# A change to a kernel

A Trainium2 kernel in Tile. Each change is traced through the code before it is run; then its result is given, and at the end why.

## The inputs

From the reference program:

~~~python
D_MODEL = 2048
BATCH = 1
SEQ = 256
DEPTH = 2
GRID_W = 64
CTX_LEN = 256
EPS = 1e-6
NA_HEADS = 8
NA_HEAD_DIM = 128
WIN_R = 8
WIN_C = 16
MLA_HEADS = 8
MLA_Q_RANK = 512
MLA_KV_RANK = 512
MLA_NOPE_DIM = 128
MLA_ROPE_DIM = 64
MLA_V_DIM = 128
MLA_SCALE = (MLA_NOPE_DIM + MLA_ROPE_DIM) ** -0.5
Q_BLOCK = 128
ROPE_BASE = 10000.0
DN_QK_HEADS = 16
DN_V_HEADS = 32
DN_K_DIM = 128
DN_V_DIM = 128
CONV_K = 5
CHUNK = 64
NA_WIDTH = NA_HEADS * NA_HEAD_DIM
MLA_WIDTH = MLA_HEADS * MLA_V_DIM
AB_MIX_WIDTH = NA_WIDTH + MLA_WIDTH
AB_SPLITS = (NA_WIDTH, NA_WIDTH, NA_WIDTH, MLA_Q_RANK, MLA_KV_RANK, MLA_ROPE_DIM, AB_MIX_WIDTH)
AB_IN_WIDTH = sum(AB_SPLITS)
DN_QK_WIDTH = DN_QK_HEADS * DN_K_DIM
DN_MIX_WIDTH = DN_V_HEADS * DN_V_DIM
DN_CONV_WIDTH = 2 * DN_QK_WIDTH + DN_MIX_WIDTH
DN_SPLITS = (DN_CONV_WIDTH, DN_MIX_WIDTH, 2 * DN_V_HEADS, 2 * DN_V_HEADS)
DN_IN_WIDTH = sum(DN_SPLITS)
F32 = jnp.float32
kernel_name = 'hybrid_na_mla_gdn_prefix_trunk'
def setup_inputs(seed: int = 0) -> dict:
    key = jax.random.key(seed)
    ks = iter(jax.random.split(key, 32))
    nrm = lambda shape, scale: jax.random.normal(next(ks), shape, F32) * scale
    ne, no = (DEPTH + 1) // 2, DEPTH // 2
    d = D_MODEL
    dt = jnp.exp(jax.random.uniform(next(ks), (no, 2, DN_V_HEADS), F32, minval=float(np.log(1e-3)), maxval=float(np.log(1e-1))))
    return {
        'x': nrm((BATCH, SEQ, d), 1.0),
        'c': nrm((BATCH, d), 1.0),
        'ctx': nrm((BATCH, CTX_LEN, d), 1.0),
        'c_ctx': nrm((d,), 1.0),
        'ab_w_mod': nrm((ne, d, 3 * d), d ** -0.5),
        'ab_b_mod': nrm((ne, 3 * d), 0.02),
        'ab_norm': 1.0 + nrm((ne, d), 0.1),
        'ab_w_in': nrm((ne, d, AB_IN_WIDTH), d ** -0.5),
        'ab_rpb': nrm((ne, NA_HEADS, 2 * WIN_R - 1, 2 * WIN_C - 1), 0.5),
        'ab_q_norm': 1.0 + nrm((ne, MLA_Q_RANK), 0.1),
        'ab_w_qb': nrm((ne, MLA_Q_RANK, MLA_HEADS * (MLA_NOPE_DIM + MLA_ROPE_DIM)), MLA_Q_RANK ** -0.5),
        'ab_kv_norm': 1.0 + nrm((ne, MLA_KV_RANK), 0.1),
        'ab_w_kvb': nrm((ne, MLA_KV_RANK, MLA_HEADS * (MLA_NOPE_DIM + MLA_V_DIM)), MLA_KV_RANK ** -0.5),
        'ab_w_out': nrm((ne, AB_MIX_WIDTH, d), AB_MIX_WIDTH ** -0.5),
        'dn_w_mod': nrm((no, d, 3 * d), d ** -0.5),
        'dn_b_mod': nrm((no, 3 * d), 0.02),
        'dn_norm': 1.0 + nrm((no, d), 0.1),
        'dn_w_in': nrm((no, d, DN_IN_WIDTH), d ** -0.5),
        'dn_conv': nrm((no, CONV_K, DN_CONV_WIDTH), CONV_K ** -0.5),
        'dn_a_log': jnp.log(jax.random.uniform(next(ks), (no, 2, DN_V_HEADS), F32, minval=1.0, maxval=16.0)),
        'dn_dt_bias': dt + jnp.log(-jnp.expm1(-dt)),
        'dn_o_norm': 1.0 + nrm((no, DN_V_DIM), 0.1),
        'dn_w_out': nrm((no, DN_MIX_WIDTH, d), DN_MIX_WIDTH ** -0.5),
        'final_norm': 1.0 + nrm((d,), 0.1),
    }
def setup_inputs(seed=0):
    import zlib
    import numpy as np
    out = dict(_drawn_inputs(seed))
    spreads = {}
    factors = {'ab_b_mod': 3.918,
     'ab_q_norm': 8.0,
     'ab_kv_norm': 4.017,
     'ab_rpb': 3.858,
     'dn_b_mod': 4.105}
    for name, (base, spread) in spreads.items():
        noise = np.random.default_rng([zlib.crc32(name.encode()), seed]).standard_normal(out[name].shape)
        drawn = base * np.exp(spread * noise) if base else spread * noise
        out[name] = __import__('jax').numpy.asarray(drawn.astype(out[name].dtype))
    for name, factor in factors.items():
        out[name] = (out[name] * factor).astype(out[name].dtype)
    return out
~~~

## The kernel

This version passes the check below. Parts that the changes do not touch are left out, as marked.

~~~python
import math
from contextlib import ExitStack, nullcontext
import concourse.bass as bass
import concourse.tile as tile
from concourse import mybir
from concourse._compat import with_exitstack
F32 = mybir.dt.float32
F32R = mybir.dt.float32r
AF = mybir.ActivationFunctionType
ALU = mybir.AluOpType
AX = mybir.AxisListType
PSUM = bass.MemoryType.PSUM
# ... lines 13 to 15 left out
T = 512
EPS = 1e-6
NA_SCALE = 128 ** -0.5
MLA_SCALE = 192 ** -0.5
NEG = -1.0e30
@with_exitstack
def trunk_kernel(ctx: ExitStack, tc: tile.TileContext, g):
    nc = tc.nc
    V, A, PE, P = nc.vector, nc.scalar, nc.tensor, nc.gpsimd
    const = ctx.enter_context(tc.tile_pool(name="const", bufs=1))
    wp = ctx.enter_context(tc.tile_pool(name="wp", bufs=2))
# ... lines 27 to 31 left out
    def scratch(name, shape):
        return dram.tile(shape, F32, name=name, tag=name)
    def cst(name, shape, src=None):
# ... lines 35 to 39 left out
    ident = cst("ident", [128, 128], g["ident"])
    ones = cst("ones", [128, 128])
# ... lines 42 to 55 left out
    def load_raw(src, n=1024):
# ... lines 57 to 59 left out
    def split(raw, m=1024):
        hi = wp.tile([128, 1024], F32R, name="whi", tag="whi", bufs=3)
        lo = wp.tile([128, 1024], F32R, name="wlo", tag="wlo", bufs=3)
# ... lines 63 to 65 left out
    def load_split(src, n=2048):
        return [split(load_raw(src[:, c:min(n, c + 1024)], min(1024, n - c)), min(1024, n - c))
                for c in range(0, n, 1024)]
    def dense(ps, w, off, kt, xh, xl, k0=0, sl=slice(0, T), first=True, last=True):
# ... lines 70 to 77 left out
    def dense2(ps, w, off, kt, x, k0=0, first=True, last=True):
# ... lines 79 to 98 left out
    def adaln(l, ps, pm, tp, order, bufs=3, after=None):
        wm, bmod, gain = ((g["ab_wm"], ab_bmod, ab_gain), (g["dn_wm"], dn_bmod, dn_gain))[l]
        for f0, n in order:
            ch, m = f0 // 4, 128 * n
            pmod = ps.tile([128, 512], F32, name="pmod", tag=pm[0], bufs=1)
            for kg in range(4):
                src = wm[ch, kg].rearrange("p (q c) -> p q c", q=4)[:, :, f0 % 4 * 128:f0 % 4 * 128 + m]
# ... lines 106 to 129 left out
            if 16 <= f0 < 32:
                f = slice(f0 - 16, f0 - 16 + n)
                V.tensor_scalar(Am[l][:, f, :], md, 1.0, None, op0=ALU.add)
                V.tensor_tensor(Am[l][:, f, :], Am[l][:, f, :], gain[:, f].unsqueeze(2).broadcast_to([128, n, 2]),
                                op=ALU.mult)
            yield
    def adaln_lanes(l, ps, pm, tp, chunks, after=None):
        wm, bmod, gain = ((g["ab_wm"], ab_bmod, ab_gain), (g["dn_wm"], dn_bmod, dn_gain))[l]
        for ch in chunks:
            acc = tp.tile([128, 2, 512], F32, name="lacc", tag="lacc", bufs=1)
            for kg in range(4):
                for i in range(2):
                    raw = tp.tile([128, 2, 512], F32, name="mraw", tag="mraw", bufs=3)
                    with tc.issue_after(after) if after else nullcontext():
                        nc.sync.dma_start(raw, wm[ch, kg].rearrange("p (q c) -> p q c", q=4)[:, 2 * i:2 * i + 2])
                    for q in range(2):
                        k = 4 * kg + 2 * i + q
                        for s in range(2):
                            if k == 0:
                                V.tensor_scalar(acc[:, s], raw[:, q], cond[:, k, s:s + 1], None, op0=ALU.mult)
                            else:
                                V.scalar_tensor_tensor(acc[:, s], raw[:, q], cond[:, k, s:s + 1], acc[:, s],
                                                       op0=ALU.mult, op1=ALU.add)
# ... lines 153 to 155 left out
            for j in range(4):
                for s in range(2):
                    PE.matmul(pt[:, j, s:s + 1], acc[:, s, j * 128:j * 128 + 128], ones[:, 0:1], start=True, stop=True)
            f = slice(4 * ch, 4 * ch + 4)
            md = mods[l][:, f]
            V.tensor_tensor(md, pt, bmod[:, f].unsqueeze(2).broadcast_to([128, 4, 2]), op=ALU.add)
            if 4 <= ch < 8:
                f = slice(4 * ch - 16, 4 * ch - 12)
                V.tensor_scalar(Am[l][:, f], md, 1.0, None, op0=ALU.add)
                V.tensor_tensor(Am[l][:, f], Am[l][:, f], gain[:, f].unsqueeze(2).broadcast_to([128, 4, 2]), op=ALU.mult)
# ... lines 166 to 170 left out
    def rstd_bcast(squares, nb, dim, ps, tag, tp, sq_tag="sq"):
        ss = ps.tile([128, 4], F32, name="ss", tag=tag, bufs=1)
        for tb in range(nb):
            for i, t in enumerate(squares[tb]):
                PE.matmul(ss[:, tb:tb + 1], t, ones[:, 0:1], start=i == 0, stop=i == len(squares[tb]) - 1)
        ms = tp.tile([128, 4], F32, name="ms", tag="ms")
        V.tensor_scalar(ms[:, :nb], ss[:, :nb], 1.0 / dim, EPS, op0=ALU.mult, op1=ALU.add)
        rs = tp.tile([128, 4], F32, name="rs", tag="rs")
        P.tensor_tensor(rs[:, :nb], ms[:, :nb], half[:, :nb], op=ALU.pow)
        dg = tp.tile([128, 4, 128], F32, name="dg", tag=sq_tag)
        rb = ps.tile([128, 512], F32, name="rb", tag=tag, bufs=1)
        for tb in range(nb):
            V.tensor_scalar(dg[:, tb], ident, rs[:, tb:tb + 1], None, op0=ALU.mult)
            PE.matmul(rb[:, tb * 128:(tb + 1) * 128], ones, dg[:, tb], start=True, stop=True)
# ... lines 185 to 187 left out
    def add_squares(acc, srcs, first, tp, n=T, sq_tag="sq", last=False):
# ... lines 189 to 195 left out
    def modulate(l, src, rb, hh, hl, tp, ks=range(KT)):
        for k in ks:
            h = tp.tile([128, T], F32, name="mh", tag="mh", bufs=3)
            for s in range(2):
                sl = slice(s * S, (s + 1) * S)
                shift = mods[l][:, k, s:s + 1]
                V.scalar_tensor_tensor(h[:, sl], src(k, s), Am[l][:, k, s:s + 1], rb[:, sl], op0=ALU.mult, op1=ALU.mult)
                A.activation(hh[:, k, sl], h[:, sl], AF.Identity, bias=shift)
                if k % 3 == 2:
                    V.scalar_tensor_tensor(hl[:, k, sl], h[:, sl], shift, hh[:, k, sl].bitcast(F32),
                                           op0=ALU.add, op1=ALU.subtract)
                else:
                    A.activation(h[:, sl], h[:, sl], AF.Identity, bias=shift)
            if k % 3 != 2:
                P.tensor_tensor(hl[:, k], h, hh[:, k].bitcast(F32), op=ALU.subtract)
# ... lines 211 to 214 left out
    x1d = scratch("x1d", [128, KT, S])
# ... lines 216 to 222 left out
    with tc.tile_pool(name="s0", bufs=2) as tp, tc.tile_pool(name="s0p", bufs=1, space=PSUM) as ps:
# ... lines 224 to 226 left out
        for j in range(0, KT, 4):
            for x, src in xs:
                nc.sync.dma_start(x[:, j:j + 4], src[:, j:j + 4])
        xq = tp.tile([128, 6, 4, S], F32, name="xq", tag="zs", bufs=1)
        sums = [xq[:, 0], xq[:, 1]]
        for j in range(0, KT, 4):
            for i, (x, _) in enumerate(xs):
                sq = xq[:, i if j == 0 else 2 + (j // 2 + i) % 4]
                A.activation(sq, x[:, j:j + 4], AF.Square)
                if j > 0:
                    V.tensor_tensor(sums[i], sums[i], sq, op=ALU.add)
        for t in sums:
            V.tensor_tensor(t[:, 0:2], t[:, 0:2], t[:, 2:4], op=ALU.add)
            V.tensor_tensor(t[:, 0], t[:, 0], t[:, 1], op=ALU.add)
        rb = rstd_bcast([b for t in sums for b in blocks_of(t[:, 0], n=S)], 4, D, ps, "pz3", tp)
# ... lines 242 to 255 left out
        for j, (k0, n) in enumerate(GROUPS):
            ahead = mods_of(j + 1) if j < end else iter(())
            for i in range(0, NS, 2):
# ... lines 259 to 262 left out
                for e in range(2):
                    if not own and j == 0:
                        A.copy(zs[:, i + e - NP], p[e])
# ... lines 266 to 275 left out
    with tc.tile_pool(name="ab", bufs=2, reuse_waits="tile") as tp, \
            tc.tile_pool(name="abp", bufs=2, space=PSUM, reuse_waits="tile") as ps:
        u, last_mm = NS, None
        mr = tc.alloc_tile_pool(name="mr", bufs=2)
        def later(pool, parts, after=None):
            for l, chunks, lanes in parts:
                if lanes:
                    yield from adaln_lanes(l, ps, "pm", pool, chunks, after)
                else:
                    yield from adaln(l, ps, ("pm", "pm"), pool, [(4 * ch, 4) for ch in chunks], after=after)
        ahead, pace = later(mr, ((0, range(8, 12), 1), (1, (0, 1), 1))), 1
        def unit(xh, xl, src=None):
            nonlocal u, last_mm
            if src is None:
                src = wab[u]
                u += 1
            p = mm_tile()
            for c in range(0, 2048, 1024):
                last_mm = dense(p, load_split(src[:, c:c + 1024], 1024), 0, 8, xh, xl, k0=c // 128, first=c == 0, last=c > 0)
# ... lines 295 to 300 left out
        def parts(src, name, n=T, scale=1.0, pool=None, bufs=1):
            t = (pool or tp).tile([128, 2, n], F32R, name=name, tag=name, bufs=bufs)
            both(t[:, 0], t[:, 1], src, scale)
            return t
        def both(hi, lo, src, scale=1.0):
            if scale == 1.0:
                A.copy(hi, src)
                V.tensor_tensor(lo, src, hi.bitcast(F32), op=ALU.subtract)
            else:
                A.mul(hi, src, scale)
                V.scalar_tensor_tensor(lo, src, scale, hi.bitcast(F32), op0=ALU.mult, op1=ALU.subtract)
        def product(ps, a, b, first, last):
            for i, (x, y) in enumerate(((0, 0), (0, 1), (1, 0))):
                PE.matmul(ps, a(x), b(y), start=first and i == 0, stop=last and i == 2)
        def attend(qT, kT, vT, h, bias=None, rope=None):
            pv = ps.tile([128, 4, 128], F32, name="pv", tag="tr", bufs=TR)
            for b in range(4):
                PE.transpose(pv[:, b], vT[:, b * 128:(b + 1) * 128], ident)
            vt = parts(pv.rearrange("p b d -> p (b d)"), "vt")
            po = ps.tile([128, T], F32, name="po", tag="st", bufs=1)
            for s in range(2):
                nk = 4 if s == 0 else 2
                c0 = 0 if s == 0 else S
                N = nk * 128
                PT = tp.tile([128, 2, 4, S], F32R, name="PT", tag="PT", bufs=1)
                for qb in range(2):
                    q0 = s * S + qb * 128
                    sp = ps.tile([128, T], F32, name="sp", tag="sp")
                    product(sp[:, :N], lambda i: qT[:, i, q0:q0 + 128], lambda i: kT[:, i, c0:T], True, rope is None)
                    if rope is not None:
                        qr, kr = rope
                        product(sp[:, :N], lambda i: qr[i][:, q0:q0 + 128], lambda i: kr[i][:, c0:T], False, True)
                    if s == 0 and bias is not None:
                        V.tensor_tensor(sp[:, :S], sp[:, :S], bias[:, qb], op=ALU.add)
                    mx = tp.tile([128, 1], F32, name="mx", tag="mx")
                    V.tensor_reduce(mx, sp[:, :N], axis=AX.X, op=ALU.max, negate=True)
                    pr = tp.tile([128, T], F32, name="pr", tag="pr")
                    sm = tp.tile([128, 1], F32, name="sm", tag="sm")
                    A.activation(pr[:, :N], sp[:, :N], AF.Exp, bias=mx, accum_out=sm)
                    rc = tp.tile([128, 1], F32, name="rc", tag="rc")
                    V.reciprocal(rc, sm)
                    V.tensor_scalar(pr[:, :N], pr[:, :N], rc, None, op0=ALU.mult)
                    pt = ps.tile([128, 4, 128], F32, name="pt", tag="tr", bufs=TR)
                    for b in range(nk):
                        PE.transpose(pt[:, b], pr[:, b * 128:(b + 1) * 128], ident)
                    qs = slice(qb * 128, (qb + 1) * 128)
                    both(PT[:, 0, :nk, qs], PT[:, 1, :nk, qs], pt[:, :nk])
                for b in range(nk):
                    c = (b if s == 0 else 2 + b) * 128
                    product(po[:, s * S:(s + 1) * S], lambda i: vt[:, i, c:c + 128], lambda i: PT[:, i, b],
                            b == 0, b == nk - 1)
                V.tensor_tensor(go[s][:, h], po[:, s * S:(s + 1) * S], go[s][:, h], op=ALU.mult)
        def keep(p, name):
            t = tp.tile([128, T], F32, name=name, tag=name, bufs=1)
            A.copy(t, p)
            return t
        def na_head(h):
            bias = tp.tile([128, 2, S], F32, name="bias", tag="bias")
            nc.sync.dma_start(bias, g["rpb"][h])
            qT = parts(unit(hh, hl), "qT", scale=NA_SCALE)
# ... lines 361 to 363 left out
        for h in range(7):
            attend(*na_head(h))
# ... lines 366 to 372 left out
        for i in range(2):
            qacc = rbl2[:, i]
            for j in range(4 * i, 4 * i + 4):
                A.copy(craw[:, j], unit(hh, hl))
                sq = add_squares(qacc, (craw[:, j],), j == 4 * i, tp, last=j == 4 * i + 3)
            rb = rstd_bcast(blocks_of(qacc, sq), 4, 512, ps, "pm", tp)
            V.tensor_copy(qacc, rb)
            rbl.append(qacc)
        krp = unit(hh, hl)
# ... lines 382 to 388 stand in the diff
            else:
                A.mul(out, p, scale)
            pp = ps.tile([128, S], F32, name="pp", tag="tr", bufs=TR)
            PE.matmul(pp, perm, out[:, :S], start=True, stop=True)
            t = tp.tile([128, S], F32, name="rtmp", tag="mtmp")
# ... lines 394 to 402 stand in the diff
        for i, gain in enumerate((q_gain, kv_gain)):
            for k in range(4):
                j = 4 * i + k
                V.scalar_tensor_tensor(craw[:, j], craw[:, j], gain[:, k:k + 1], rbl[i], op0=ALU.mult, op1=ALU.mult)
                A.copy(ch[:, j], craw[:, j])
                V.tensor_tensor(ch[:, 8 + j], craw[:, j], ch[:, j].bitcast(F32), op=ALU.subtract)
# ... lines 409 to 420 stand in the diff
            for j, (k0, name, sc) in enumerate(((0, "qT", MLA_SCALE), (4, "kT", 1.0), (4, "vT", 1.0))):
# ... lines 422 to 430 stand in the diff
        gx = parts_tile("gx")
        gh, gl = gx[:, 0], gx[:, 1]
        for k in range(KT):
            for s in range(2):
                sl = slice(s * S, (s + 1) * S)
                A.copy(gh[:, k, sl], go[s][:, k])
                V.tensor_tensor(gl[:, k, sl], go[s][:, k], gh[:, k, sl].bitcast(F32), op=ALU.subtract)
        x1 = [abx.tile([128, KT, S], F32, name="x1A", tag="xA"), abx.tile([128, KT, S], F32, name="x1B", tag="xB")]
        qacc = tp.tile([128, T], F32, name="qacc", tag="rope", bufs=1)
        for j in range(KT):
# ... lines 441 to 446 left out
            for s in range(2):
                sl = slice(s * S, (s + 1) * S)
                V.scalar_tensor_tensor(x1[s][:, j], p[:, sl], mods[0][:, 32 + j, s:s + 1], xr[:, sl],
                                       op0=ALU.mult, op1=ALU.add)
# ... lines 451 to 458 left out
        modulate(1, lambda k, s: x1[s][:, k], rb, hh, hl, tp)
        steps(ahead)
        mr.release()
    abx.release()
    dnp = ctx.enter_context(tc.tile_pool(name="dnp", bufs=1, reuse_waits="tile"))
    def dcst(name, shape, src=None):
        t = dnp.tile(shape, F32, name=name, tag=name)
# ... lines 466 to 473 stand in the diff
    egm = dcst("egm", [128, 2, 128])
    eglb = dcst("eglb", [128, 2, 2, 128])
    DW = g["dn_w"]
    U_BA, U_K, U_Q, U_Z, U_V = 0, 1, 17, 33, 65
    spk = [scratch(f"spk{i}", [128, 768]) for i in range(16)]
    spt = [scratch(f"spt{i}", [128, 1024]) for i in range(16)]
# ... lines 480 to 485 stand in the diff
        n = sl.stop - sl.start
        dense(p[:, :n], w, 0, KT, hh, hl, sl=sl)
        return p[:, :n]
    turn = {}
    def alt(name, shape):
        turn[name] = 1 - turn.get(name, 1)
        return vp.tile(shape, F32, name=name, tag=f"{name}{turn[name]}", bufs=1)
    def conv_begin(p, ch, out, x):
        x = x[:, :p.shape[-1]]
        A.copy(x, p)
        A.activation(out, p, AF.Copy, scale=taps[:, ch, 2:3])
        return x
    def conv_taps(x, ch, out, which):
        p3 = x.rearrange("p (s t) -> p s t", t=S)
        o3 = out.rearrange("p (s t) -> p s t", t=S)
        for t in which:
            d = t - 2
            i0, i1 = max(0, -d), S - max(0, d)
            V.scalar_tensor_tensor(o3[:, :, i0:i1], p3[:, :, i0 + d:i1 + d], taps[:, ch, t:t + 1], o3[:, :, i0:i1],
                                   op0=ALU.mult, op1=ALU.add)
    def pair(t):
        return slice(0, 4, 3) if t == 0 else slice(1, 3)
    def tile_act(dst, src, func, halves):
        for st in range(dst.shape[-1] // 128):
            d, c = dst[:, st * 128:(st + 1) * 128], src[:, st // 2 * S:st // 2 * S + S]
# ... lines 511 to 516 left out
    def by_pair(dst, src):
        A.copy(dst.rearrange("p s (h b i) -> p s b h i", h=2, b=2), src.rearrange("p s (b h i) -> p s b h i", b=2, h=2))
    def by_chunk(dst, src):
        for b in range(2):
            for h in range(2):
                nc.sync.dma_start(dst[64 * h + 32 * b:64 * h + 32 * b + 32], src[quad(b, h)])
    def quad(b, h):
        q = 2 * b + h
        return slice(32 * q, 32 * q + 32)
    FULL, XS = slice(0, T), slice(0, S)
    vp = ctx.enter_context(tc.tile_pool(name="vp", bufs=2, reuse_waits="tile"))
    def conv_silu(u, sl, ch, halves):
        return conv_of(dunit(u, sl), ch, halves)
    def conv_of(p, ch, halves):
        n = p.shape[-1]
        acc = vp.tile([128, T], F32, name="acc", tag="acc")[:, :n]
        conv_taps(conv_begin(p, ch, acc, alt("cin", [128, T])), ch, acc, (1, 3, 0, 4))
# ... lines 534 to 537 left out
    def project(u, p):
        for i in range(p.shape[-1] // 128):
            x = x_of[u].rearrange("p (c i) -> p c i", c=4)[:, pair(i % 2)]
            V.scalar_tensor_tensor(x, p[:, i * 128:i * 128 + 128].rearrange("p (h i) -> p h i", h=2),
                                   mods[1][:, 32 + u, 0:1], x, op0=ALU.mult, op1=ALU.add)
    with tc.tile_pool(name="dn", bufs=2, reuse_waits="tile") as tp, \
            tc.tile_pool(name="dnps", bufs=2, space=PSUM, reuse_waits="tile") as ps:
        gst = tp.tile([128, 2, 16, 4, 2], F32, name="gst", tag="QKm", bufs=1)
        km = tp.tile([128, 1024], F32, name="km", tag="kq0", bufs=1)
        bst = km[:, 0:256].rearrange("p (u a k s h) -> p u a k s h", u=8, a=2, k=2, s=4)
# ... lines 548 to 557 stand in the diff
        t2 = tp.tile([128, T], F32, name="t2", tag="rhs")
        nea = tp.tile([128, 1], F32, name="nea", tag="nea", bufs=1)
        hi = slice(64, 128)
        A.activation(bg[:64], p[:64], AF.Sigmoid)
        A.activation(t1[hi], p[hi], AF.Identity, bias=ad[hi, 1:2])
        A.activation(t2[hi], t1[hi], AF.Abs)
        A.activation(t2[hi], t2[hi], AF.Exp, scale=-1.0)
        A.activation(t2[hi], t2[hi], AF.Ln, bias=1.0)
        V.scalar_tensor_tensor(t1[hi], t1[hi], 0.0, t2[hi], op0=ALU.max, op1=ALU.add)
        A.activation(nea[hi], ad[hi, 0:1], AF.Exp)
        V.tensor_scalar(bg[hi], t1[hi], nea[hi], -1.0, op0=ALU.mult, op1=ALU.mult)
        pb = ps.tile([128, 4, 128], F32, name="pb", tag="ks")
        bgp = alt("ac2", [128, T])
        tile_act(bgp, bg, AF.Copy, True)
        for st in range(4):
            PE.transpose(pb[:, st], bgp[:, st * 128:(st + 1) * 128], ident)
        for d in range(2):
            V.tensor_copy(gst[:, d], pb[:, :, 64 + 32 * d:96 + 32 * d].rearrange("p s (k h) -> p k s h", h=2))
            bs = pb[:, :, 32 * d:32 * d + 32].rearrange("p s (u k h) -> p k u s h", k=2, h=2)
# ... lines 577 to 585 stand in the diff
                PE.matmul(pg[:, i], l, gfl[:, d], start=True, stop=True)
            for h in range(2):
                a = (d + h) % 2
                r = slice(64 * h, 64 * h + 64)
                A.activation(neg[r, a], pg[r, 0], AF.Exp)
                A.activation(egm[r, a], pg[r, 1], AF.Exp)
                A.activation(eglb[:, a, h], pg[:, 2 + h], AF.Exp)
        V.tensor_scalar(neg, neg, -1.0, None, op0=ALU.mult)
        NTs = {}
        def head(kh):
            sg, k2 = kh // 2, kh % 2
            nrm = tp.tile([128, 4], F32, name="nrm", tag="nrm")
# ... lines 598 to 603 stand in the diff
                PE.transpose(pt[:, st], ack[:, st * 128:(st + 1) * 128], ident)
            junk = tp.tile([128, 128], F32, name="junk", tag="qtok", bufs=1)
            for st in range(4):
                A.activation(junk, pt[:, st], AF.Square, accum_out=nrm[:, st:st + 1])
            acq = conv_of(pq, kh, False)
            sq = km[:, 512:768].rearrange("p (s t) -> p s t", s=2)
            A.activation(sq.rearrange("p s t -> p (s t)"), acq, AF.Square)
            yield
            ss = ps.tile([128, 2], F32, name="qss", tag="tr", bufs=1)
            for st in range(2):
                PE.matmul(ss[:, st:st + 1], sq[:, st], ones[:, 0:1], start=True, stop=True)
            V.tensor_scalar(qeps[:, kh], ss, 128 * EPS, 128 * EPS * EPS, op0=ALU.mult, op1=ALU.add)
            sp = tp.tile([128, 1792], F32, name="sp", tag="sp", bufs=1)
            kq = sp[:, 0:768].rearrange("p (s t) -> p s t", s=6)
            ktok = sp[:, 768:1280].rearrange("p (s t) -> p s t", s=4)
            AT = sp[:, 1280:1792].rearrange("p (a t h i) -> p a t h i", a=2, t=2, h=2)
            ak = ack.rearrange("p (s t) -> p s t", s=4)
            by_pair(kq[:, 0:2], ak[:, 0:2])
            by_pair(kq[:, 4:6], ak[:, 2:4])
            A.copy(kq[:, 2:4], acq.rearrange("p (s t) -> p s t", s=2))
            A.copy(ktok, pt)
            P.tensor_tensor(nrm, nrm, epsv, op=ALU.add)
# ... lines 626 to 641 stand in the diff
            kk = ps.tile([128, 4, 128], F32, name="kk", tag="kk", bufs=1)
            for st in range(4):
                kt = st if st < 2 else st + 2
                for b in range(2):
                    for h in range(2):
                        r, c, m = quad(b, h), slice(64 * h + 32 * b, 64 * h + 32 * b + 32), slice(64 * h, 64 * h + 64)
# ... lines 648 to 661 stand in the diff
            by_chunk(spt[kh], sp[:, 768:1792])
        def inverse(sg):
            NTu = NTs[sg].rearrange("p a k s h i -> p (a k s h) i")
            U = tp.tile([128, 2, 32, 64], F32, name="U", tag="U", bufs=1)
            X = tp.tile([128, 32, 32], F32, name="X", tag="X", bufs=1)
            L = tp.tile([128, 32, 32], F32, name="L", tag="L", bufs=1)
            P.memset(U[64:128, 0, 0:16, 0:32], 0.0)
            P.memset(U[0:64, 1, 16:32, 32:64], 0.0)
            for b in range(2):
                r = slice(64 * b, 64 * b + 64)
# ... lines 672 to 674 left out
            V.tensor_tensor(bt, bst[:, sg].rearrange("p a k s h -> p a (k s) h"),
                            kinv[:, 2 * sg:2 * sg + 2].rearrange("p k s -> p (k s)").unsqueeze(1).unsqueeze(3)
                            .broadcast_to([128, 2, 8, 2]), op=ALU.mult)
            bv = tp.tile([128, 32], F32, name="bv", tag="bv", bufs=1)
            V.transpose(bv, bt.rearrange("p a c h -> p (a c h)"))
            P.memset(X, 0.0)
            P.memset(X.rearrange("p i j -> p (i j)")[:, 0:1024:33], 1.0)
            for k in range(31):
                rows, cols = slice(k + 1, 32), slice(0, k + 1)
                n, m = 31 - k, k + 1
                o = tp.tile([128, 16 * 16], F32, name="outer", tag="outer")[:, :n * m].rearrange("p (n m) -> p n m", n=n)
                V.scalar_tensor_tensor(o, L[:, rows, k:k + 1].broadcast_to([128, n, m]), bv[:, k:k + 1],
                                       X[:, k:k + 1, cols].broadcast_to([128, n, m]), op0=ALU.mult, op1=ALU.mult)
                V.tensor_tensor(X[:, rows, cols], X[:, rows, cols], o, op=ALU.subtract)
                yield
            (V if sg == 7 else P).tensor_tensor(X, X, bv.unsqueeze(2).broadcast_to([128, 32, 32]), op=ALU.mult)
            for b in range(2):
                r, c = slice(64 * b, 64 * b + 64), slice(32 * b, 32 * b + 32)
                V.transpose(U[r, 0, :, c].rearrange("p u i -> p i u"), X[r])
                yield
                V.transpose(U[r, 1, :, c].rearrange("p u j -> p j u"), X[r].rearrange("p i j -> p j i"))
                yield
            lo, hi = slice(0, 32), slice(32, 64)
            def left(d):
                px = ps.tile([128, 16, 32], F32, name="px", tag="xu")
                for u in range(16):
                    for h in range(2):
                        r1, r2 = quad(0, h), quad(1, h)
                        PE.matmul(px[r2, u], NTu[r1, 16 * d + u, hi], U[r1, 1, 16 * d + u, lo], start=True, stop=True,
# ... lines 704 to 711 left out
            pu = [ps.tile([128, 16, 32], F32, name="pu", tag="xu") for _ in range(2)]
            for u in range(16):
                for d in range(2):
                    for h in range(2):
                        r2 = quad(1, h)
                        out = quad(0, h) if d == 0 else r2
                        ab = Xs[d][r2, u], U[r2, 0, 16 * d + u, hi]
                        PE.matmul(pu[d][out, u], ab[d], ab[1 - d], start=True, stop=True,
                                  tile_position=(r2.start, out.start))
            for d in range(2):
                out, off = (slice(0, 64), hi) if d == 0 else (slice(64, 128), lo)
                A.copy(U[out, d, 16 * d:16 * d + 16, off], pu[d][out])
# ... lines 724 to 761 left out
        def v_store(kh, j, pv):
            for st, t in enumerate(v_of[kh]):
                for i in range(2):
                    A.activation(t[:, i, j], pv[:, 2 * st + i], AF.Copy, scale=vnorm[:, kh, 2 * st + i:2 * st + i + 1])
        def values(kh):
            v_tiles(kh)
            for j in range(2):
                ac2 = conv_silu(U_V + 2 * kh + j, FULL, 32 + 2 * kh + j, False)
                pv = ps.tile([128, 4, 128], F32, name="pvv", tag="tr", bufs=1)
                for st in range(4):
                    PE.transpose(pv[:, st], ac2[:, st * 128:(st + 1) * 128], ident)
# ... lines 773 to 810 left out
        for n, tag, size in (("b", "NT0", 2048), ("c", "NT1", 2048), ("e", "U", 4096), ("f", "sp", 1792), ("g", "kq0", 1024),
# ... lines 812 to 815 left out
        for t in ubc + ubx + ab:
            P.memset(t, 0.0)
        zb = [ubx, ubc, ab]
        kq = [pair_of((("g", 0), ("g", 1)), [4, 128]),
              [tp.tile([128, 2, 128], F32, name="kq1", tag=t, bufs=1) for t in ("QKm", "qtok")]]
# ... lines 821 to 830 left out
        ksp = tp.tile([128, 2, 2, 2, 128], F32R, name="ksp", tag="X", bufs=1)
        vns = pair_of((("f", 6), ("h", 0)), [2, 128])
        def blocks(dst, src):
            nc.sync.dma_start(dst[0:64, :, :, 0:64], src[0:64])
            for a in range(2):
                nc.sync.dma_start(dst[64:128, a, :, 64:128], src[64:128, 1 - a])
# ... lines 837 to 851 left out
        def split_keys(o):
            h, l = ksp[:, o.s, 0], ksp[:, o.s, 1]
            A.copy(h, o.kt)
            P.tensor_tensor(l, o.kt, h.bitcast(F32), op=ALU.subtract)
        def step(o, n):
# ... lines 857 to 864 left out
            pks = ps.tile([128, 4, 128], F32, name="pks", tag=("xu", "kk")[s], bufs=2 - s)
            if not first:
                for i in range(2 - s):
                    for h in range(2):
                        r = slice(64 * h, 64 * h + 64)
                        PE.matmul(pks[r, 2 * i:2 * i + 2], o.kq[:, 2 * i + t, r], St[:, (h + a) % 2],
                                  start=True, stop=True, tile_position=(0, r.start))
                R = Rs[s]
                for e in range(2):
                    V.scalar_tensor_tensor(R[:, e], pks[:, e], neg[:, a, u0 + e:u0 + e + 1], o.v[:, t, e],
                                           op0=ALU.mult, op1=ALU.add)
            if s == 0 and n < 2:
                for e in range(2):
                    A.activation(o.ot[:, t, e], pks[:, 2 + e], AF.Copy, scale=neg[:, a, u0 + e:u0 + e + 1])
            yield
            ptr = ps.tile([128, 4, 128], F32, name="ptr", tag="ks")
            for e in range(2):
                PE.matmul(ptr[:, e], o.ub[:, a, t * 2 + e], R[:, e], start=True, stop=True)
            if not last:
                vs = vss[s]
                for e in range(2):
                    A.activation(vs[0][:, e], ptr[:, e], AF.Copy, scale=egm[:, a, u0 + e:u0 + e + 1])
            if s == 0:
                vn = vns[n % 2]
                A.copy(vn, ptr[:, 0:2])
            if not last:
                for e in range(2):
                    V.scalar_tensor_tensor(vs[1][:, e], ptr[:, e], egm[:, a, u0 + e:u0 + e + 1],
                                           vs[0][:, e].bitcast(F32), op0=ALU.mult, op1=ALU.subtract)
            yield
            if not last:
                p0 = pks[:, 2:4] if s == 1 else ps.tile([128, 2, 128], F32, name="psu", tag="xu")
                psu = [p0, ptr[:, 2:4]]
                for i, (x, y) in enumerate(((0, 0), (0, 1), (1, 0))):
                    for h in range(2):
                        r = slice(64 * h, 64 * h + 64)
                        PE.matmul(psu[h].rearrange("p h v -> p (h v)"), ksp[r, s, x, t],
                                  vs[y][r].rearrange("p h v -> p (h v)"), start=i == 0, stop=i == 2,
                                  tile_position=(64 * h, 0))
                for h in range(2):
                    d = (h + a) % 2
                    if first:
                        A.copy(St[:, d], psu[h])
                    else:
                        for e in range(2):
                            V.scalar_tensor_tensor(St[:, d, e], St[:, d, e], eglb[:, a, h, u0 + e:u0 + e + 1],
                                                   psu[h][:, e], op0=ALU.mult, op1=ALU.add)
# ... lines 912 to 954 left out
        def hi():
            j = len(wt)
            if j < len(W):
# ... lines 958 to 960 left out
                A.copy(h, raws[j])
                wt.append([h])
        def lo():
            j = len(wt) - 1
            if len(wt[j]) == 1:
                h = wt[j][0]
                w = wp.tile([128, 1024], F32R, name="wlo", tag="wlo", bufs=3)
                V.tensor_tensor(w, raws[j], h.bitcast(F32), op=ALU.subtract)
# ... lines 969 to 982 left out
        def value_unit(q):
            o = Unit()
            o.kh, o.j = 1 + q // 2, q % 2
            o.ch = 32 + 2 * o.kh + o.j
# ... lines 987 to 997 left out
        def gate(k, n, go=None):
# ... lines 999 to 1001 left out
            A.copy(gh[:, k:k + n], go)
            P.tensor_tensor(gl[:, k:k + n], go, gh[:, k:k + n].bitcast(F32), op=ALU.subtract)
# ... lines 1004 to 1026 left out
        order = tc.manual_schedule(engines={mybir.EngineType.PE, mybir.EngineType.DVE, mybir.EngineType.Activation})
        order.__enter__()
        hi(), lo()
# ... lines 1030 to 1034 left out
        for st in range(-2, 64 + LAG):
# ... lines 1036 to 1051 left out
            X = step(xs[j], m) if j >= 0 else nothing()
# ... lines 1053 to 1062 left out
            if prev is not None and st % 2 == 0:
                acc = vp.tile([128, T], F32, name="acc", tag="acc")
                x = conv_begin(prev.p, prev.ch, acc, vp.tile([128, T], F32, name="cin", tag="cin0", bufs=1))
# ... lines 1066 to 1070 left out
            take(X, 1)
            take(C, 1)
            hi()
            take(dn, cut[0])
            if prev is not None and st % 2 == 0:
                conv_taps(x, prev.ch, acc, (1, 3))
            if not vals:
                lo()
            if m < 2:
                take(fins, 1)
            take(X, 1)
            take(C, 1)
            if prev is not None and st % 2 == 1:
                pv = ps.tile([128, 4, 128], F32, name="pvv", tag="tr", bufs=1)
                for b in range(4):
                    PE.transpose(pv[:, b], ac2[:, b * 128:(b + 1) * 128], ident)
# ... lines 1087 to 1090 left out
            if not vals:
                hi()
            take(dn, cut[1])
            lo()
            take(X, 1)
            take(C, 1)
            take(dn, cut[2])
            take(X, 1)
            if x is not None and prev is not None and st % 2 == 0:
                conv_taps(x, prev.ch, acc, (0, 4))
# ... lines 1101 to 1121 left out
        for u in [v for e in range(KT - NE) for v in (e, NE + e)]:
            k0 = 24 if u < NE else 0
            w = load_split(g["dn_wo"][u][:, 128 * k0:], 4096 - 128 * k0)
            p = mm_tile() if i % 2 else ps.tile([128, T], F32, name="mm2", tag="ks")
# ... lines 1126 to 1135 left out
        for u in range(0, KT, 2):
            x = xp_of[u // 2]
            V.tensor_tensor(x, x, rb[:, :S].unsqueeze(1).broadcast_to([128, 2, S]), op=ALU.mult)
            (nc.sync, nc.scalar)[u // 2 % 2].dma_start(g["out"][:, u:u + 2], x)
def _layout(inputs):
    import numpy as np
    f = lambda n: np.ascontiguousarray(np.asarray(inputs[n]))
    r = {}
    def fm(a):
        return np.ascontiguousarray(a.T.reshape(-1, 128, a.shape[0]).transpose(1, 0, 2))
    def units(w, kt=None):
        K, C = w.shape
        return np.ascontiguousarray(w.reshape(K // 128, 128, C // 128, 128).transpose(2, 1, 0, 3)).reshape(C // 128, 128, K)
# ... lines 1149 to 1151 left out
    cond = np.empty((128, KT, 2), np.float32)
# ... lines 1153 to 1155 left out
    r["vecs"] = np.ascontiguousarray(np.concatenate(
        [vec(f("ab_norm")[0]), vec(f("dn_norm")[0]), vec(f("final_norm")), vec(f("ab_q_norm")[0]),
         vec(f("ab_kv_norm")[0]), vec(f("ab_b_mod")[0]), vec(f("dn_b_mod")[0]), vec(f("dn_o_norm")[0])], 1))
    for l, n in (("ab_wm", "ab_w_mod"), ("dn_wm", "dn_w_mod")):
        w = f(n)[0].reshape(4, 4, 128, 12, 512)
        r[l] = np.ascontiguousarray(w.transpose(3, 0, 2, 1, 4)).reshape(12, 4, 128, 2048)
    w = f("ab_w_in")[0]
    o = np.cumsum([0, 1024, 1024, 1024, 512, 512, 64, 2048])
    na = np.arange(3072).reshape(3, 8, 128).transpose(1, 0, 2).reshape(-1)
    kr = np.arange(o[5], o[6])
    cols = np.concatenate([np.arange(o[6], o[7]), na[:2688], np.arange(o[3], o[5]), kr, kr, na[2688:]])
    r["ab_w"] = units(w[:, cols])
    wq = f("ab_w_qb")[0].reshape(512, 8, 192)
    wkv = f("ab_w_kvb")[0].reshape(512, 8, 256)
    r["ab_wqr"] = np.ascontiguousarray(units(wq[:, :, 128:].reshape(512, 512)).transpose(1, 0, 2)).reshape(128, 2048)
    wb = np.concatenate([wq[:, :, :128], wkv], 2).reshape(512, 8 * 384)
    r["ab_wb"] = np.ascontiguousarray(units(wb).reshape(8, 3, 128, 512).transpose(0, 2, 1, 3)).reshape(8, 128, 1536)
    r["ab_wo"] = units(f("ab_w_out")[0])
    t = np.arange(256)
    row, col = t // 64, t % 64
    c0 = np.clip(col - 8, 0, 48)
# ... lines 1177 to 1180 left out
    rpp = np.concatenate([rp.reshape(8, -1), np.full((8, 1), NEG, np.float32)], 1)
    idx = np.where(inside, dr * 31 + np.clip(dc, 0, 30), 15 * 31)
    r["rpb"] = np.ascontiguousarray(rpp[:, idx].reshape(8, 2, 128, 256).transpose(0, 2, 1, 3))
    r["ident"] = np.eye(128, dtype=np.float32)
    p = np.arange(128)
    d = p % 64
    inv = (np.float32(10000.0) ** (-np.arange(16, dtype=np.float32) / np.float32(16))).astype(np.float32)
    pos = np.where((d < 32)[:, None], row[None, :], col[None, :]).astype(np.float32)
    ang = (pos * inv[d % 16][:, None]).astype(np.float32)
    sgn = np.where(d % 32 < 16, -1, 1).astype(np.float32)[:, None]
    perm = np.zeros((128, 128), np.float32)
    perm[p ^ 16, p] = 1
    r["ropet"] = np.concatenate([np.cos(ang).astype(np.float32), np.sin(ang).astype(np.float32) * sgn, perm], 1)
    w = f("dn_w_in")[0]
    cols = np.concatenate([np.arange(12288, 12416), np.arange(2048, 4096), np.arange(0, 2048),
                           np.arange(8192, 12288), np.arange(4096, 8192)])
    r["dn_w"] = units(w[:, cols])
    r["taps"] = np.ascontiguousarray(f("dn_conv")[0].reshape(5, 64, 128).transpose(2, 1, 0))
    ad = np.zeros((128, 2), np.float32)
    ad[64:, 0] = f("dn_a_log")[0].reshape(-1)
    ad[64:, 1] = f("dn_dt_bias")[0].reshape(-1)
    r["ad"] = ad
    r["dn_wo"] = units(f("dn_w_out")[0])
    p, j = np.arange(128)[:, None], np.arange(128)[None, :]
    h = lambda n: n % 64 // 32
    t = lambda n: n // 64 * 32 + n % 32
    hj, tj = j // 64, j % 64
    c = np.arange(64)[None, :]
# ... lines 1209 to 1217 stand in the diff
    import concourse.tile as _tile
    nc = _bacc.Bacc("TRN2", target_bir_lowering=False, num_devices=1)
    g = {n: nc.dram_tensor(n, a.shape, F32, kind="ExternalInput").ap() for n, a in arrays.items()}
    g["out"] = nc.dram_tensor("out", (128, KT, S), F32, kind="ExternalOutput").ap()
    with _tile.TileContext(nc, schedule_with_timeline_sim=True) as tc:
        trunk_kernel(tc, g)
    return nc
def kernel(**inputs):
    import numpy as np
# ... lines 1227 to 1230 left out
    o = np.asarray(r.results[0]["out"])
    return np.ascontiguousarray(o.transpose(2, 1, 0)).reshape(1, S, D)
~~~

## The check

Each version is built for the chip and then run in the instruction-level simulator with its race detector on. The run must end, and the outputs must be finite and agree with the reference within bounds. A version can fail by a data race, a semaphore race, a deadlock, NaN or inf, wrong values, a read of memory that it has not written, or a refusal by the build. The simulator fills memory that was never written with NaN and refuses most reads of bytes that still belong to an earlier tile. Tile gives a tile its slot at its first write; tiles of one tag take their slots in the order in which the code first writes them, while other ready work may be reordered; a deadlock over slots is found when the kernel is built.

## Change 1, to the kernel above

~~~diff
--- before.py
+++ after.py
@@ -382,7 +382,7 @@
         rt = tp.tile([128, 2 * S + 128], F32, name="ropet", tag="ropet", bufs=1)
         nc.scalar.dma_start(rt, g["ropet"])
         cosT, sinT, perm = rt[:, :S], rt[:, S:2 * S], rt[:, 2 * S:]
-        def roped(p, hi, lo, scale):
+        def roped(p, scale, parts_of):
             out = tp.tile([128, T], F32, name="rope", tag="rope", bufs=1)
             if scale == 1.0:
                 A.copy(out, p)
@@ -394,9 +394,10 @@
             V.tensor_tensor(t, pp, sinT, op=ALU.mult)
             V.tensor_tensor(out[:, :S], out[:, :S], cosT, op=ALU.mult)
             V.tensor_tensor(out[:, :S], out[:, :S], t, op=ALU.add)
-            both(hi, lo, out)
+            for r, hi, lo in parts_of:
+                both(hi, lo, out[r])
         kr = tp.tile([128, 2, T], F32R, name="kr", tag="kr", bufs=1)
-        roped(krp, kr[:, 0], kr[:, 1], 1.0)
+        roped(krp, 1.0, [(slice(0, 128), kr[:, 0], kr[:, 1])])
         na7 = na_head(7)
         cx = parts_tile("cx")
         ch, qr = cx[:, 0], cx[:, 1]
@@ -409,12 +410,16 @@
         cr.release()
         mr = tc.alloc_tile_pool(name="mr2", bufs=2, reuse_waits="tile")
         ahead = later(mr, ((1, (2, 3, 8), 0),))
+        rows = slice(0, 64), slice(64, 128)
         attend(*na7)
         w = load_split(g["ab_wqr"])
         for j in range(4):
             p = mm_tile()
             dense(p, w, j * 512, 4, ch, ch[:, 8:])
-            roped(p, qr[:, j], qr[:, 4 + j], MLA_SCALE)
+            for e in range(2):
+                A.activation(qr[rows[1 - e], 4 * j + 2 * e:4 * j + 2 * e + 2],
+                             ones[rows[1 - e], 0:1].unsqueeze(2).broadcast_to([64, 2, T]), AF.Copy, scale=0.0)
+            roped(p, MLA_SCALE, [(rows[e], *[qr[rows[e], 4 * j + 2 * e + i] for i in range(2)]) for e in range(2)])
         for h in range(8):
             w = load_split(g["ab_wb"][h], 1536)
             o = []
@@ -422,9 +427,8 @@
                 p = mm_tile()
                 last_mm = dense(p, w, j * 512, 4, ch, ch[:, 8:], k0)
                 o.append(keep(p, name) if name == "vT" else parts(p, name, scale=sc))
-            r = slice(64 * (h % 2), 64 * (h % 2) + 64)
             steps(ahead, 1)
-            attend(*o, 8 + h, None, ([qr[r, 4 * i + h // 2] for i in range(2)], [kr[r, i] for i in range(2)]))
+            attend(*o, 8 + h, None, ([qr[:, 2 * h + i] for i in range(2)], [kr[:, i] for i in range(2)]))
         steps(ahead)
         steps(later(mr, ((1, (9,), 0),), last_mm))
         pace = 0
@@ -466,8 +470,8 @@
         if src is not None:
             nc.sync.dma_start(t, src)
         return t
-    incl = dcst("incl", [128, 3, 64], g["dnc"][:, 1152:1344].rearrange("p (a n) -> p a n", a=3))
-    seg = dnp.tile([128, 3, 128], F32R, name="seg", tag="seg")
+    side = dnp.tile([128, 3, 64], F32R, name="side", tag="side")
+    idr = dnp.tile([128, 128], F32R, name="idr", tag="idr")
     taps = dcst("taps", [128, 64, 5], g["taps"])
     ad = dcst("ad", [128, 2], g["ad"])
     neg = dcst("neg", [128, 2, 128])
@@ -480,6 +484,7 @@
     spu = [scratch(f"spu{i}", [128, 2, 16, 64]) for i in range(8)]
     spz = [scratch(f"spz{i}", [128, 2, S]) for i in range(16)]
     god = scratch("god", [128, 28, S])
+    sums = [scratch(f"sums{d}", [128, 256]) for d in range(2)]
     def dunit(u, sl):
         w = load_split(DW[u])
         p = mm_tile()
@@ -548,10 +553,12 @@
         kinv, knorm = [km[:, c:c + 64].rearrange("p (k s) -> p k s", s=4) for c in (256, 320)]
         vnorm = tp.tile([128, 16, 4], F32, name="vnorm", tag="vnorm", bufs=1)
         qeps = tp.tile([128, 16, 2], F32, name="qeps", tag="qeps", bufs=1)
-        ch = tp.tile([128, 1792], F32, name="cumh", tag="sp", bufs=1)[:, :1152].rearrange("p (a n) -> p a n", a=9)
-        nc.sync.dma_start(ch, g["dnc"][:, 0:1152].rearrange("p (a n) -> p a n", a=9))
+        cons = tp.tile([128, 1792], F32, name="cons", tag="sp", bufs=1)[:, :1600]
+        nc.sync.dma_start(cons, g["dnc"])
+        ch = cons[:, 0:768].rearrange("p (a n) -> p a n", a=6)
         cum, rest, hones = ch[:, 0:2], ch[:, 2:4], ch[:, 4:6]
-        A.copy(seg, ch[:, 6:9])
+        A.copy(side, cons[:, 768:960].rearrange("p (a n) -> p a n", a=3))
+        A.copy(idr, ident)
         p = dunit(U_BA, FULL)
         bg = vp.tile([128, T], F32, name="bg", tag="acc")
         t1 = vp.tile([128, T], F32, name="t1", tag="acc")
@@ -577,9 +584,28 @@
             for k in range(2):
                 V.tensor_copy(bst[:, :, d, k], bs[:, k])
         gfl = gst.rearrange("p a k s h -> p a (k s h)")
-        ghl = [tp.tile([128, 2, 128], F32R, name=f"ghl{i}", tag=f"ghl{i}", bufs=1) for i in range(2)]
-        A.copy(ghl[0], gfl)
-        V.tensor_tensor(ghl[1], gfl, ghl[0].bitcast(F32), op=ALU.subtract)
+        pgt = ps.tile([128, 2, 128], F32, name="pgt", tag="ks")
+        for d in range(2):
+            PE.matmul(pgt[:, d], gfl[:, d], cum[:, d], start=True, stop=True)
+        gts = tp.tile([128, 2, 2, 128], F32R, name="gts", tag="X", bufs=1)
+        gcol = [tp.tile([128, 8, 64], F32R, name=f"gcol{d}", tag="rhs") for d in range(2)]
+        grow = [tp.tile([128, 2, 128], F32R, name=f"grow{d}", tag=f"ghl{d}", bufs=1) for d in range(2)]
+        for d in range(2):
+            g_in = pgt[:, d].rearrange("p (b h i) -> p b h i", b=2, h=2)
+            g_hl = [gts[:, d, x].rearrange("p (h b i) -> p b h i", b=2, h=2) for x in range(2)]
+            A.copy(g_hl[0], g_in)
+            V.tensor_tensor(g_hl[1], g_in, g_hl[0].bitcast(F32), op=ALU.subtract)
+            nc.sync.dma_start(sums[d], gts[:, d].bitcast(F32).rearrange("p x n -> p (x n)"))
+            A.copy(gcol[d].rearrange("p u i -> p (u i)"), cons[:, 960:1472])
+            for e in range(2):
+                A.copy(grow[d][:, e], cons[:, 1472:1600])
+        def load_sums(kh):
+            for d in range(2):
+                src = sums[d][8 * kh:8 * kh + 8]
+                for h in range(2):
+                    nc.sync.dma_start(grow[d][32:48, kh % 2].bitcast(F32).rearrange("r (b h i) -> r h b i", b=2, h=2)[:, h],
+                                      src.rearrange("u (x h b i) -> (u x) h b i", x=2, h=2, b=2)[:, h])
+                nc.sync.dma_start(gcol[d][0:4].bitcast(F32), src.rearrange("u (r i) -> r u i", r=4))
         for d in range(2):
             pg = ps.tile([128, 4, 128], F32, name="pg", tag="ks")
             for i, l in enumerate((cum[:, d], rest[:, d], hones[:, 0], hones[:, 1])):
@@ -598,6 +624,7 @@
             DTs = []
             ack = conv_silu(U_K + kh, FULL, 16 + kh, True)
             yield
+            load_sums(kh)
             pq = dunit(U_Q + kh, XS)
             pt = ps.tile([128, 4, 128], F32, name="ptk", tag="ks")
             for st in range(4):
@@ -626,16 +653,12 @@
             P.tensor_tensor(knorm[:, kh], nrm, root, op=ALU.pow)
             V.reciprocal(kinv[:, kh], nrm)
             for d, c, n in ((0, 0, 4), (1, 2, 4), (1, 1, 2)):
-                pd = ps.tile([128, 512], F32, name="pd", tag="xu")[:, :128 * n]
-                for i in range(2):
-                    rhs = tp.tile([128, 8, 64], F32R, name="rhs", tag="rhs")[:, :2 * n]
-                    sh = [128, 2 * n, 64]
-                    P.tensor_tensor(rhs, ghl[i].bitcast(F32)[:, d, kh * 8:kh * 8 + 2 * n].unsqueeze(2).broadcast_to(sh),
-                                    incl[:, c].unsqueeze(1).broadcast_to(sh), op=ALU.mult)
-                    PE.matmul(pd, seg[:, c], rhs.rearrange("p u i -> p (u i)"), start=i == 0, stop=i == 1)
+                pd = ps.tile([128, 512], F32, name="pd", tag="xu")[:, :128 * n].rearrange("p (u i) -> p u i", i=64)
+                PE.matmul(pd, idr, side[:, c].unsqueeze(1).broadcast_to([128, 2 * n, 64]), start=True, stop=False)
+                PE.matmul(pd, grow[d][:, kh % 2], gcol[d][:, :2 * n], start=False, stop=True)
                 DTs.append(tp.tile([128, n, 2, 64], F32, name="DT", tag="DT") if n == 4 else
                            tp.tile([128, n, 2, 64], F32, name="DTo", tag="DTo", bufs=1))
-                A.activation(DTs[-1].rearrange("p s h i -> p (s h i)"), pd, AF.Exp)
+                A.activation(DTs[-1].rearrange("p s h i -> p (s h) i"), pd, AF.Exp, scale=-1.0 if c == 2 else 1.0)
             yield
             if k2 == 0:
                 NTs[sg] = tp.tile([128, 2, 2, 4, 2, 64], F32, name="NT", tag=f"NT{sg % 3}", bufs=1)
@@ -648,14 +671,10 @@
                         mv = kq[:, kt:kt + 3:2, m] if st < 2 else kq[:, kt:kt + 1, m]
                         PE.matmul(kk[r, st, 0:128 if st < 2 else 64], kq[:, kt, c], mv, start=True, stop=True,
                                   tile_position=(0, r.start))
-            QKm = tp.tile([128, 2, 2, 64], F32, name="QKm", tag="QKm", bufs=1)
-            for d in range(2):
-                V.tensor_tensor(QKm[:, d], kk[:, 0:2, 64:128], incl[:, d].unsqueeze(1).broadcast_to([128, 2, 64]),
-                                op=ALU.mult)
             for d in range(2):
                 V.tensor_tensor(NTs[sg][:, d, k2], DTs[d], kk[:, :, 0:64].unsqueeze(2).broadcast_to([128, 4, 2, 64]),
                                 op=ALU.mult)
-                V.tensor_tensor(AT[:, d], DTs[2 * d][:, 0:2], QKm[:, d].unsqueeze(2).broadcast_to([128, 2, 2, 64]),
+                V.tensor_tensor(AT[:, d], DTs[2 * d][:, 0:2], kk[:, 0:2, 64:128].unsqueeze(2).broadcast_to([128, 2, 2, 64]),
                                 op=ALU.mult)
                 yield
             nc.sync.dma_start(spk[kh], sp[:, 0:768])
@@ -1209,9 +1228,12 @@
     cum = [(h(p) == hj) & m for m in (t(p) <= tj, t(p) >= tj)]
     rest = [(h(p) == hj) & m for m in (t(p) > tj, t(p) < tj)]
     hon = [np.broadcast_to(h(p) == e, (128, 128)) for e in range(2)]
-    seg = [(h(p) == h(j)) & m for m in (t(p) > t(j), t(p) < t(j), t(p) >= t(j))]
-    inc = [t(p) <= c, t(p) >= c, t(p) < c]
-    r["dnc"] = np.concatenate([m.astype(np.float32) for m in cum + rest + hon + seg + inc], 1)
+    far = np.float32(1e30)
+    side = [np.where(t(p) > c, -far, 0), np.where(t(p) < c, -far, 0), np.where(t(p) > c, far, 0)]
+    u = np.arange(512)[None, :] // 64
+    cols = np.where((p >= 32) & (p < 48) & ((p - 32) // 2 == u), -1, 0)
+    rows = (p < 4) & (h(j) == p % 2)
+    r["dnc"] = np.concatenate([m.astype(np.float32) for m in cum + rest + hon + side + [cols, rows]], 1)
     return r
 def _program(arrays):
     import concourse.bacc as _bacc
~~~

### Trace

1. Hunks in the diff's order.
 - `roped` takes a list of (rows, hi, lo).
 - `kr` is still filled over 128 rows.
 - `qr` goes from 8 used slots to 16, with unused half rows zeroed by `A.activation`.
 - `attend` gets full 128-row `qr[:, 2*h+i]` and `kr[:, i]`.
 - `incl` and `seg` become `side` [128,3,64] and `idr` [128,128].
 - Two DRAM scratches `sums{d}` [128,256] are new.
 - `cons` (tag "sp") holds `dnc`, 1600 columns.
 - `ghl` and its split become `pgt` (tag "ks"), `gts` (tag "X"), `gcol` (tag "rhs"), `grow` (tags "ghl0/1") and `load_sums`.
 - `head` calls `load_sums(kh)`.
 - `pd` is made of two matmuls and `Exp` gets a scale.
 - `QKm` is removed.
 - `_layout` builds `side`, `cols` and `rows`.

2. Do the `qr` slots fit and match? The same tile family is indexed as `ch[:, 8 + j]` up to 15, so 16 slots exist. For j=0, e=0, slots 0,1 get rows 0:64 and a zero in rows 64:128; e=1 uses slots 2,3 the other way round. For j=3, e=1 the slots are 14,15. Head h=2j+e reads `2*h+i` = 4j+2e+i, the same slots. `kr` holds the key in both halves (`kr, kr` in `cols`), so the zero rows add 0 times a finite value. That contraction is right.

3. Is the zeroing legal? `ones[...,0:1].unsqueeze(2).broadcast_to([64,2,T])` is a zero-step read on 64 partitions, `AF.Copy` with scale 0.0 gives 0, and start partitions are 0 or 64. `both(hi, lo, out[r])` keeps the same rows on both sides. Scale is already applied inside `out`. This closes at `else: A.mul(out, p, scale)`.

4. Widths of `dnc`: six 128-wide blocks make 768; three of 64 reach 960; `cols` 512 reaches 1472; `rows` 128 reaches 1600. The slices 768:960, 960:1472 and 1472:1600 agree. `cons` is cut from 1792 columns, so it fits "sp". Reads of `cons` precede the first `sp` write in `head`.

5. Tags and space. `side` is 768 B like `incl`, and `idr` is 512 B against 1536 B for `seg`. `gts` is 2 KiB in the 4 KiB "X" slot, free until `inverse`. `grow` is 1 KiB per tag, like `ghl`. On "rhs", `t2` takes one slot, `gcol0` the second, and `gcol1` reuses `t2`'s after `bg` is formed. In `head` the old `rhs` tiles are gone, so nothing printed there competes for these slots. Later uses in left-out lines come after the last `pd`.

6. Are unwritten bytes read by the K=128 matmul? `gcol` is filled whole from `cons`, `grow` likewise for both e, and `load_sums` overwrites only rows 0:4 and 32:48. Elsewhere one factor is zero and both are written. Ordering of these DMAs against matmuls and of `sums` writes against reads is left to tracked tiles, `sums` included as a `dram.tile`. These are plain copies on the sync queue with F32 on both sides, so no cast arises.

7. What should `pd` hold? The old code had `seg = (h(p) == h(j)) & t(p) > t(j)`, with h(j)=j%64//32. So output partition j is in pair layout 64b+32h+i, chunk h, time 32b+i. The kk writes confirm it: rows `quad(b, h)` = 32(2b+h), moving columns the 64 times of chunk h. With G the cumulative sum, the wanted value for c=0 is G[chunk h(j), time i] − G[chunk h(j), t(j)].

8. Signs and masks. For c=0 and 1, G_i − G_j is the old segment sum, with −1e30 where masked. For c=2, suffix sums give G_j − G_i, so the scale −1 and +1e30 are right. `cols` puts −1 where (p−32)//2 = u, matching the (u x) rows of `grow`. For n=2, `gcol[:, :4]` covers s=0,1. Masked entries become exp(−1e30)=0, so dropping `QKm` loses nothing. Signs close.

9. Now the layout of G. `pgt[:, d]` = gfl.T @ cum, so its columns follow cum's j: `hj, tj = j // 64, j % 64`. Column 64·chunk + time, chunk-major. The same cum as stationary feeds `neg[r, a]` with r=64h per chunk, which agrees.
 The copy reads `"p (b h i) -> p b h i"` from pgt: label b is really the chunk, label h the time half. It writes through `"p (h b i) -> p b h i"`: position 64·(time half) + 32·chunk + i. For instance pgt column 32 (chunk 0, time 32) goes to gts column 64; column 64 (chunk 1, time 0) goes to gts column 32. So `gts` is in pair layout.

10. Does `gcol` expect that? `src.rearrange("u (r i) -> r u i", r=4)` puts columns 64·(r%2)..+63 in row r. Row 0 is therefore chunk 0 times 0..31, then chunk 1 times 0..31. But `rows = (p < 4) & (h(j) == p % 2)` picks row parity by the chunk of j. It needs row 0 to be chunk 0, times 0..63. The orders disagree.

11. Does `grow` undo it? The destination view is `"r (b h i) -> r h b i"` at 64b+32h+i and the source `(x h b i)` at 64h+32b+i. gts column 64 goes to grow column 32, which is chunk 0 time 32. So `grow` ends chunk-major, while partition j=32 must be chunk 1 time 0. This transfer would be right only if `gts` were chunk-major. Both consumers agree with each other and disagree with the copy in step 9.

12. Numbers, c=0. For j=31 (chunk 0, time 31), i=32: wanted G[0,32] − G[0,31], one decay, at most 0. Obtained: gcol row 0 column 32 = G[1,0], minus grow column 31 = G[0,31]. G[0,31] sums 32 negative decays, so the result is positive, about 31 decays. The mask is 0 here, since t(j)=31 ≤ 32.
 Middle: j=63 (chunk 1, time 31), i=32 obtains G[1,32] − G[0,63], also about +31 decays. Last: j=127, i=63 obtains G[1,63] − G[1,63] = 0, right by luck.

13. How large is the exponent? Decay is −exp(a_log)·softplus(proj + dt_bias), with exp(a_log) up to 16 and softplus(dt_bias) up to 0.1, raised by a projection of spread above 1. Strong heads among 64 reach some 2 to 4 per token, giving exponents of 60 to above 100. fp32 exp overflows at about 88.7. Even below that, `NTs` (DT·kk) enters the off-diagonal block through `left`'s matmul with `NTu[r1, .., hi]`, and `AT` multiplies values already scaled by U, so factors multiply. Inf, then inf−inf or 0·inf, is to be expected. If no head were that strong, the outputs would be finite and wrong.

14. Forecast. The build has no visible objection, and no unordered access appears. The MLA half is sound. The cumulative sums reach both operands of the `pd` matmul with chunk and time half exchanged, on every schedule. Decay ratios that must be at most 1 become exponentials of large positive numbers. The first symptom should be inf or NaN, with finite wrong values as the lesser alternative.

Verdict before the run: it produces NaN or inf (chance of passing: 5 in 100).

### Result

The version produced NaN or inf.

~~~text
NonfiniteError: dt.float32@pd_13970_set:[[512, 128], [1, 512]]_acted has 882 nonfinite elements, 1.3458251953125%
~~~

## Trying a fix

Step 9 found this: the copy into `gts` swaps chunk and time half, though both loads expect chunk-major. The 882 nonfinite elements among the [512, 128] of `pd_13970` are `Exp` of the positive exponents in steps 12 and 13. The copy must keep `cum`'s column order.

~~~diff
--- before.py
+++ after.py
@@ -592,6 +592,6 @@
         grow = [tp.tile([128, 2, 128], F32R, name=f"grow{d}", tag=f"ghl{d}", bufs=1) for d in range(2)]
         for d in range(2):
-            g_in = pgt[:, d].rearrange("p (b h i) -> p b h i", b=2, h=2)
-            g_hl = [gts[:, d, x].rearrange("p (h b i) -> p b h i", b=2, h=2) for x in range(2)]
+            g_in = pgt[:, d]
+            g_hl = [gts[:, d, x] for x in range(2)]
             A.copy(g_hl[0], g_in)
             V.tensor_tensor(g_hl[1], g_in, g_hl[0].bitcast(F32), op=ALU.subtract)
~~~

With `gts` chunk-major, the four rows of `gcol` are each chunk's 64 times, and `load_sums` turns `grow` into the pair layout of `pd`'s partitions. All unmasked exponents become at most 0 apart from rounding. The patch changes no size, tag or ordering. What remains is a hidden fault in the left-out consumers of masked `NTs` entries, now 0, or the rounding of differences of long sums; both look unlikely. Chance of passing: 88 in 100.

The patched version passed the check.

The run confirms that keeping chunk-major order in `gts` cures the fault (the patched version was not run on a chip). In the message, `[512, 128]` is a step and a count, not a shape: the tile has 128 partitions of 512 elements, and 882 of those 65,536 are the 1.3458 percent printed. It gives up no part of the change and adds no order. The same repair could be made in both loads instead, permuting for `gcol` and copying straight for `grow`. The risk named for left-out consumers of masked `NTs` entries was a guess; the check met no such fault.

## Why change 1 failed

The rule is the code's index arithmetic: an order stored in `sums` must be the one that both loads assume, here the order of `cum`'s columns. Before the change, `seg` and `incl` summed each segment directly, so no column order was stored. A chip would compute the same exponents, so the failing version would be harmed there too (not run).

The trace in hindsight. Step 9 found the exchanged order, and steps 10 and 11 showed that both consumers need the other one; these deciding steps hold.

The "2 to 4 per token" of step 13 was an estimate. The run settles only that some exponents passed about 88.7. With equal decays, over the 31 decays of step 12, that is about 2.9 a token, but unequal chunks can reach it with a lower average, since the two operands can come from different chunks. The inf − inf chain there was not needed, because the `Exp` output is itself nonfinite. Step 5's "Later uses in left-out lines come after the last `pd`" was a guess, which the passing run supports only indirectly.

To carry over. When a rewrite turns direct sums into differences of stored cumulative sums, follow one off-diagonal column index through every rearranged view and DMA to both operands. One permutation too many can turn a decay factor of at most 1 into an exponential of a large positive number.
